# A change to a kernel

A Trainium2 kernel in Tile. Each change is traced through the code before it is run; then its result is given, and at the end why.

## The inputs

From the reference program:

~~~python
D_MODEL = 1024
BATCH = 1
SEQ = 512
DEPTH = 1
GRID_W = 64
HEAD_DIM = 64
A_HEADS = D_MODEL // (2 * HEAD_DIM)
A_KV_HEADS = A_HEADS // 4
A_WINDOW = 128
A_BLOCK = 128
B_HEADS = D_MODEL // (2 * HEAD_DIM)
B_KH_MAX = 8
B_KW = 16
D_FF = 4 * D_MODEL
EPS = 1e-6
A_WIDTH = A_HEADS * HEAD_DIM
A_KV_WIDTH = A_KV_HEADS * HEAD_DIM
B_WIDTH = B_HEADS * HEAD_DIM
IN_WIDTH = A_WIDTH + 2 * A_KV_WIDTH + 3 * B_WIDTH + 2 * D_MODEL
DEPTH_2 = 2
N_Q_HEADS = 8
N_KV_HEADS = 2
GQA_GROUP = N_Q_HEADS // N_KV_HEADS
ATTN_WIDTH = N_Q_HEADS * HEAD_DIM
KV_WIDTH = N_KV_HEADS * HEAD_DIM
N_CONV_GROUPS = 8
CONV_WIDTH = N_CONV_GROUPS * HEAD_DIM
MIX_WIDTH = ATTN_WIDTH + CONV_WIDTH
CONV_K = 3
WINDOW = 128
BLOCK = 128
D_FF_2 = 2816
NORM_EPS = 1e-6
Q_END = ATTN_WIDTH
K_END = Q_END + KV_WIDTH
V_END = K_END + KV_WIDTH
CB_END = V_END + CONV_WIDTH
CC_END = CB_END + CONV_WIDTH
CH_END = CC_END + CONV_WIDTH
IN_WIDTH_2 = CH_END
_drawn_inputs = setup_inputs
def setup_inputs(seed=0):
    out = dict(first_inputs(seed))
    for name, value in second_inputs(seed + 1).items():
        if name != "x":
            out[name + "_2"] = value
    return out
def setup_inputs(seed=0):
    import zlib
    import numpy as np
    out = dict(_drawn_inputs(seed))
    spreads = {}
    factors = {'norm_mix': 5.75,
     'b_gate': 21.407,
     'sink': 8.0,
     'rpb': 4.143,
     'attn_sink_2': 3.43,
     'norm_mlp': 6.297}
    for name, (base, spread) in spreads.items():
        noise = np.random.default_rng([zlib.crc32(name.encode()), seed]).standard_normal(out[name].shape)
        drawn = base * np.exp(spread * noise) if base else spread * noise
        out[name] = __import__('jax').numpy.asarray(drawn.astype(out[name].dtype))
    for name, factor in factors.items():
        out[name] = (out[name] * factor).astype(out[name].dtype)
    return out
~~~

## The kernel

This version passes the check below. Parts that the changes do not touch are left out, as marked.

~~~python
from contextlib import ExitStack
import numpy as np
import concourse.bass as bass
import concourse.tile as tile
from concourse import mybir
from concourse._compat import with_exitstack
F32 = mybir.dt.float32
F32R = mybir.dt.float32r
AF = mybir.ActivationFunctionType
ALU = mybir.AluOpType
PSUM = bass.MemoryType.PSUM
P = 128
S = 512
H = S // 2
D = 1024
KC = D // P
HD = 64
EPS = 1e-6
BIG = 1.0e30
QS = HD ** -0.5
UNIT = 1024
RAW_BUFS = 5
# ... lines 23 to 28 stand in the diff
VEC = {v: i for i, v in enumerate(VEC_NAMES)}
V_BG = 8 * len(VEC_NAMES)
V_CV = V_BG + 16
V_N = V_CV + 24
PRODUCTS = (1, 2, 6, 7, 5, 4, 3)
# ... lines 34 to 46 left out
    ends = np.cumsum(sizes)
    return [list(range(e - n, e)) for e, n in zip(ends, sizes)]
SLICES1 = cut([4, 4, 6, 6, 6, 6])
SLICES2 = cut([4, 6, 6, 6])
# ... lines 51 to 60 stand in the diff
        places, done = 3 * len(ps), 0
        for i, p in enumerate(ps):
            for j, group in enumerate(((1, 2), (6, 7), (5, 4))):
                steps += [("P", p, k) for k in group]
                upto = len(atoms) * (3 * i + j + 1) // places
                steps += atoms[done:upto]
# ... lines 67 to 75 stand in the diff
def pairs2(ms):
    return list(ms)
def _two_heads(base, c):
    a = np.arange(HD)
# ... lines 80 to 82 left out
def weight_plan():
    rows = np.arange(D)
# ... lines 85 to 87 left out
    def tile_(key, arr, layer, r, c, parts=(0, 1)):
        blocks[key] = (arr, layer, r, [c])
        items.extend((key, p) for p in parts)
    for key in MIX1_HEAD + FILL_AB + GB_ORDER:
        kind = key[0]
        if kind in ("pa", "pb"):
            tile_(key, "w_proj_a" if kind == "pa" else "w_proj_b", 0, attn_rows if kind == "pa" else half, _block(0, key[1]))
        elif kind == "qa":
            tile_(key, "w_in", 0, rows, _two_heads(0, key[1]))
# ... lines 97 to 103 stand in the diff
            if step[0] in ("P", "R"):
                key = (name,) + step[:2]
                blocks[key] = (None, layer, rows, ups(step[1]))
                items.append((key, step[2]))
            elif step[0] == "D":
                key = (name, "D", step[1], step[2])
                blocks[key] = (down, layer, np.concatenate([_block(0, k) for k in slices[step[1]]]), [_block(0, step[2])])
                items.append((key, step[3]))
    ffn("mlp", SLICES1, pairs1, lambda m: [("w_up", _block(0, m)), ("w_up", _block(0, m + 1))], "w_down", 0)
    for l in range(2):
        for f in ("ffn1", "ffn2"):
            ffn((l, f), SLICES2, pairs2, lambda m, f=f: [(f"{f}_wg_2", _block(0, m)), (f"{f}_wu_2", _block(0, m))],
                f"{f}_wd_2", l)
            if f == "ffn2":
                break
            for key in MIX2_HEAD + FILL_C:
# ... lines 120 to 126 stand in the diff
        if key in where:
            continue
        arr, layer, r, cols = blocks[key]
        if arr is None:
            where[key] = [(len(units), 0), (len(units) + 1, 0)]
            units += [[(name, layer, r, c)] for name, c in cols]
        else:
            w = len(r)
            last = units[-1] if units else None
            if last and not pair_unit(last, blocks) and sum(len(b[2]) for b in last) + w <= UNIT:
                where[key] = [(len(units) - 1, sum(len(b[2]) for b in last))]
# ... lines 138 to 150 left out
def mask_b():
    out = np.zeros((P, 2, 48), np.float32)
    for v, i in enumerate((0, 3)):
# ... lines 154 to 158 left out
    return out.reshape(P, 2 * 48)
@with_exitstack
def two_blocks(ctx, tc, plan, xT, wstream, vecs, sinks, rpb_g, dists, masks, outT):
# ... lines 162 to 167 stand in the diff
    at_p = ctx.enter_context(tc.tile_pool(name="at", bufs=3))
    sm_p = ctx.enter_context(tc.tile_pool(name="sm", bufs=3))
    acc_p = ctx.enter_context(tc.tile_pool(name="acc", bufs=3, space=PSUM))
    y_p = ctx.enter_context(tc.tile_pool(name="yp", bufs=1, space=PSUM))
    sp_p = ctx.enter_context(tc.tile_pool(name="sp", bufs=2, space=PSUM))
# ... lines 173 to 182 stand in the diff
    ident = cst.tile([P, P], F32, name="ident")
    ones = cst.tile([P, P], F32, name="ones")
    onec = cst.tile([P, 1], F32, name="onec")
    dummy = cst.tile([P, 1], F32, name="dummy")
    epst = cst.tile([P, 1], F32, name="epst")
    dst = cst.tile([P, 640], F32, name="dst")
    msk = cst.tile([P, 2, 48, 1], F32, name="msk")
    snk = cst.tile([P, 3, 8], F32, name="snk")
    nsnk = cst.tile([P, 3, 8], F32, name="nsnk")
    hbg = cst.tile([P, 16], F32, name="hbg")
# ... lines 193 to 198 stand in the diff
        assert len(got) == n, "no free slot"
        for i in got:
# ... lines 201 to 208 stand in the diff
    xl = [slot[2 * n + 1] for n in range(KC)]
    xop = list(zip(xh, xl))
    xs = []
    for i in range(4):
        s = slot[7 * i:7 * i + 7]
        lo, hi = slice(0, H), slice(H, S)
        xs.append({"b11": (s[0][:, lo], s[1][:, lo]), "t1": (s[0][:, hi], s[1][:, hi]),
                   "b21": (s[2][:, lo], s[3][:, lo]), "b22": (s[2][:, hi], s[3][:, hi]),
                   "t2": (s[4][:, lo], s[5][:, lo]), "t3": (s[4][:, hi], s[5][:, hi]),
                   "t4": (s[6][:, lo], s[6][:, hi]), "slots": s})
    st = {"unit": 0, "split": 0, "next": 0, "off": 0}
    raw, ready, live, sums_of, uses, combined = {}, {}, set(), {}, {}, set()
    for key, _ in items:
        for u, _ in where[key]:
# ... lines 223 to 229 left out
        r = raw_p.tile([P, UNIT], F32, tag="raw", name=f"raw{u}")
# ... lines 231 to 233 left out
        raw[u] = r
# ... lines 235 to 238 left out
    def combine(idx):
# ... lines 240 to 242 left out
        key, part = items[idx]
# ... lines 244 to 252 left out
    def split_item(idx):
        key, part = items[idx]
        combine(idx)
        h = wt_p.tile([P, S], F32R, tag="wh", name=f"wh{idx}")
        lo = wt_p.tile([P, S], F32R, tag="wl", name=f"wl{idx}")
# ... lines 258 to 275 left out
        for u, _ in where[key]:
# ... lines 277 to 286 left out
    def split_to(idx):
        oldest = min(live) if live else st["next"]
        idx = min(idx, oldest + RING - 1, len(items) - 1)
        while st["split"] <= idx:
            split_item(st["split"])
            st["split"] += 1
    def item(key, part, ahead=None):
# ... lines 294 to 299 left out
    def done(idx):
        live.discard(idx)
        ready.pop(idx)
    class hid_of:
        def __init__(self, hid, ms):
            self.hid, self.ms = hid, ms
        def __len__(self):
            return len(self.ms)
        def __getitem__(self, k):
            return pair_of(self.hid[self.ms[k]])
    class Tile:
        def __init__(self, key, opnd, pool=None):
# ... lines 312 to 318 stand in the diff
            for kc in order:
                part = 0 if kc < parts_of(self.key, 0)[1] else 1
                for p in range(part + 1):
                    if p not in self.got:
                        self.fetch(p)
                h, lo = ready[self.got[part]]
                k0, k1 = parts_of(self.key, part)
                c = slice((kc - k0) * P, (kc - k0) * P + P)
                hx, lx = self.opnd[kc]
                self.n += 1
                end = self.n == len(self.opnd)
                nc.tensor.matmul(self.ps, h[:, c], hx, start=(self.n == 1), stop=False)
                nc.tensor.matmul(self.ps, h[:, c], lx, start=False, stop=False)
                nc.tensor.matmul(self.ps, lo[:, c], hx, start=False, stop=end)
                self.left[part] -= 1
                if self.left[part] == 0:
                    done(self.got[part])
        def mm_part(self, part):
            k0, k1 = parts_of(self.key, part)
            self.mm(range(k0, k1))
    deferred, evacs, spaced = [], [], []
    def flush():
        todo, deferred[:] = deferred[:], []
        for f in todo:
# ... lines 343 to 354 stand in the diff
        def one():
            held["t"] = Tile(key, opnd)
            held["t"].mm_part(0)
        def two():
# ... lines 359 to 365 stand in the diff
        t0 = Tile(keys[0], opnd)
        t0.mm(order[:n_e])
        t1 = Tile(keys[1], opnd)
        t1.mm(order[:n_e])
        if n_e:
            t0.mm(order[n_e:])
            t1.mm(order[n_e:])
        else:
            for t in (t0, t1):
                t.fetch(0)
                t.fetch(1)
            for kc in order:
                t0.mm([kc])
                t1.mm([kc])
        if after:
            second = after()
            t2 = Tile(keys[2], opnd)
            t2.mm(order[:3])
            second()
            evs[0](t0.ps)
            evs[1](t1.ps)
            t2.mm(order[3:])
            evs[2](t2.ps)
        else:
            evs[0](t0.ps)
            evs[1](t1.ps)
    def ft(name):
        return ft_p.tile([P, S], F32, tag="ft", name=name)
    def big(tag, name):
        return at_p.tile([P, 768], F32, tag=tag, name=name)
    def split_act(src, hi, lo):
        nc.scalar.copy(hi, src)
        nc.vector.tensor_tensor(lo, src, hi.bitcast(F32), ALU.subtract)
    def bank(name, wide=False):
        t = sp_p.tile([P, 1024], F32, tag="sp", name=name)
        return t if wide else t[:, :512]
# ... lines 402 to 420 stand in the diff
        add = squares(n, sqa, "a", adder=adder)
        nc.scalar.activation(xh[n], x[n], AF.Copy, scale=g)
# ... lines 423 to 450 stand in the diff
            nc.scalar.activation(s[2], x[n], AF.Copy, scale=g)
            nc.vector.scalar_tensor_tensor(t.rearrange("p (a q) -> p a q", a=2), x[n][:, None, hi].to_broadcast([P, 2, H]), g,
                                           xg.pop(n - 4).rearrange("p (a q) -> p a q", a=2), ALU.mult, ALU.subtract)
            nc.scalar.copy(s[4], t)
            nc.vector.scalar_tensor_tensor(u[:, lo], x[n][:, lo], g, t[:, lo], ALU.mult, ALU.subtract)
            nc.vector.scalar_tensor_tensor(s[3], x[n], g, s[2].bitcast(F32), ALU.mult, ALU.subtract)
            nc.scalar.copy(s[6][:, lo], u[:, lo])
            nc.vector.tensor_tensor(s[5], t, s[4].bitcast(F32), ALU.subtract)
            add = square()
            nc.vector.tensor_tensor(s[6][:, hi], u[:, lo], s[6][:, lo].bitcast(F32), ALU.subtract)
# ... lines 461 to 468 stand in the diff
            for i in range(4):
# ... lines 470 to 475 stand in the diff
        nc.vector.tensor_tensor(dg.rearrange("p (i t) -> p i t", i=4), ident[:, None, :].to_broadcast([P, 4, P]),
                                v4[:, :, None].to_broadcast([P, 4, P]), ALU.mult)
        return dg
    def spread(dg, sp):
        nc.tensor.matmul(sp, ones, dg, start=True, stop=True)
        return sp
    def make_inv(new_bank=bank, copy=True):
        vp = var_of(new_bank("varp"), "a")
        v4 = sm_p.tile([P, 4], F32, tag="v4", name="v4")
        nc.scalar.activation(v4, vp[:, 0:4], AF.Sqrt, bias=epst)
        nc.vector.reciprocal(v4, v4)
        dg = diagonal(v4)
        def second():
            sp = spread(dg, new_bank("spread"))
            if copy:
                nc.scalar.copy(inv, sp)
            return sp
        return second
    def preload(func):
        nc.scalar.activation(dummy, epst, func)
    def vcols(key):
        o = 8 * VEC[key]
        return vec[:, o:o + 8]
    def make_attention(kind, q, k, v, y, bias_of, sink_idx, band):
        def keys(i):
            return [i + b for b in band if 0 <= i + b < 4]
        state = {}
        def qk(s):
# ... lines 504 to 506 left out
            sp = bank(f"s{kind}{s}", True).rearrange("p (g k) -> p g k", g=2)
# ... lines 508 to 531 left out
        def soft(s):
# ... lines 533 to 539 left out
            def rest():
                if sink_idx is not None:
                    nc.vector.tensor_tensor(den[:, 0:2], den[:, 0:2], mx[:, 6:8], ALU.add)
                nc.vector.reciprocal(den[:, 2:4], den[:, 0:2])
                for g in range(2):
                    nc.vector.tensor_scalar(t[:, g, :n], t[:, g, :n], den[:, 2 + g:3 + g], None, ALU.mult)
            return rest
        def tr(s):
            t, mx, n, ks = state[s]
            pp = bank(f"pt{kind}{s}", True)
            pv = pp.rearrange("p (j g q) -> p j g q", g=2, q=P)
            for j in range(len(ks)):
# ... lines 552 to 558 stand in the diff
            ks = state.pop(s)
            if i == 0:
                evacuate()
                flush()
            vh, vl = v(c)
            if i % 2 == 0:
                state["y"] = bank_y(f"y{kind}{s}").rearrange("p (a g q) -> p a g q", a=2, g=2)
            yp = state["y"]
            last = len(ks) - 1
            for jj, j in enumerate(ks):
# ... lines 569 to 577 stand in the diff
    def run_attention(steps, fillers, needs, head=1):
        n = len(steps)
        slots = n + TR_LAG + 1
        hold = [50, 51]
        assert all(i in free for i in hold)
        free[:] = [i for i in free if i not in hold]
        total = sum(f[1] for f in fillers)
        parts, have, cost = [], set(), [0.0]
        queue = list(fillers)
        def fill():
# ... lines 588 to 594 left out
            have.add(key)
        def fill_to(share, slack):
            while (queue or parts) and cost[0] < total * share - slack:
                fill()
        for _ in range(2 * head):
            fill()
        total -= cost[0]
        cost[0] = 0.0
        for s in range(slots):
# ... lines 604 to 617 stand in the diff
                rest = steps[s][1](steps[s][4])
                split_to(st["next"] + 2)
                rest()
            fill_to((s + 1) / slots, 0.05)
        assert not queue and not parts
        evacuate()
        flush()
        give(hold)
    def scaled(ps, name, scale=1.0):
        t = ft(name)
# ... lines 628 to 632 left out
    def scaled_by_columns(ps, name, scale=1.0):
# ... lines 634 to 638 left out
    def ev_split(ids, scale=1.0, turn=scaled):
        def f(ps):
            split_act(turn(ps, "evs", scale), slot[ids[0]], slot[ids[1]])
        return f
    def ev_v(ids, turn=scaled):
        def f(ps):
            t = turn(ps, "evv")
            def to_tokens():
                vp = bank("vtr")
                for j in range(4):
                    nc.tensor.transpose(vp[:, P * j:P * j + P], t[:, P * j:P * j + P], ident)
                split_act(vp, slot[ids[0]], slot[ids[1]])
            deferred.append(to_tokens)
        return f
    def y_plain(ids, frees, when_done=None):
        def f(c, ip, yp):
            if c not in ids:
                ids[c] = take(2, late=True)
            hi, lo = pair_of(ids[c])
            cs = slice(256 * ip, 256 * ip + 256)
            for g in range(2):
                r = slice(HD * g, HD * g + HD)
                src = yp[r, :, g, :]
                nc.scalar.copy(hi[r, cs].rearrange("p (a q) -> p a q", a=2), src)
                nc.vector.tensor_tensor(lo[r, cs].rearrange("p (a q) -> p a q", a=2), src,
                                        hi[r, cs].rearrange("p (a q) -> p a q", a=2).bitcast(F32), ALU.subtract)
            if ip == 1:
                give(frees(c))
                if c == 3 and when_done is not None:
                    when_done.append(True)
        return f
    def ev_res(n, scale, prepare):
        def f(ps):
            nc.vector.scalar_tensor_tensor(x[n], ps, scale, x[n], ALU.mult, ALU.add)
            if prepare:
                prepare(n)
        return f
# ... lines 676 to 683 left out
    for _ in range(RAW_BUFS - 2):
# ... lines 685 to 698 left out
    ar = list(range(KC))
# ... lines 700 to 710 left out
        def f(ps):
            nc.scalar.activation(mg[n], scaled(ps, "evg"), AF.Tanh, scale=0.5, bias=hbg[:, n:n + 1])
        return f
    def ev_pa(n):
        def f(ps):
            nc.vector.scalar_tensor_tensor(mg[n], mg[n], 1.0, ps, ALU.add, ALU.mult)
# ... lines 717 to 719 left out
        def f(ps):
            gbt[n] = t = scaled(ps, f"gb{n}")
            nc.scalar.activation(t, t, AF.Tanh, scale=0.5, bias=hbg[:, 8 + n:9 + n])
        return f
    def fill(key):
        def make():
# ... lines 726 to 732 left out
            ids = take(2)
# ... lines 734 to 740 left out
        def f(c, i):
            if (kind, c) not in bias_cache:
                bt = big("bias", f"al{kind}{c}").rearrange("p (g k) -> p g k", g=2)
                for g in range(2):
                    nc.vector.tensor_scalar(bt[:, g, :w], dst[:, d0:d0 + w], -(2.0 ** -(c + 4 * g + 1)), None, ALU.mult)
                bias_cache[(kind, c)] = bt
            bt = bias_cache[(kind, c)]
            return bt[:, :, P:] if i == 0 else bt
# ... lines 749 to 755 left out
    def rpb_bias(c, i):
# ... lines 757 to 760 left out
        lo, hi = (P, 384) if i == 0 else (0, 256) if i == 3 else (0, 384)
# ... lines 762 to 783 left out
    give([i for c in range(4) for i in ya[c]])
    mo = [take(2, late=True) for _ in range(KC)]
    def ev_pb(n):
        def f(ps):
            t = gbt.pop(n)
            nc.vector.scalar_tensor_tensor(
                t.rearrange("p (r c) -> p r c", r=8), t.rearrange("p (r c) -> p r c", r=8), 1.0,
                ps.rearrange("p (c r) -> p r c", r=8), ALU.add, ALU.mult)
            nc.vector.tensor_tensor(t, mg[n], t, ALU.add)
            nc.gpsimd.dma_start(x[n], xv[:, n, :])
            split_act(t, slot[mo[n][0]], slot[mo[n][1]])
        return f
    for key in GB_ORDER:
        if key[0] == "gb":
            linear(key, xop, ev_gb(key[1]))
# ... lines 799 to 816 stand in the diff
            key = (name, "P", m)
            if p == 1:
                held[m] = {"X": acc_p.tile([P, S], F32, tag="acc", name=f"X{m}"), "g": ft(f"g{m}"), "u": ft(f"u{m}")}
            d = held[m]
            if p in (2, 7):
                d["YZ"] = bank(f"YZ{m}")[:, :H]
            out = d["YZ"] if p in (2, 7, 4) else d["X"][:, :H]
            idx = item(key, p, 0)
            h, l = ready[idx]
            for k in range(4):
                hx, lx = xs[k][A_OF[p]]
                c = slice(P * k, P * k + P)
                first = k == 0 and p in (1, 2, 7)
# ... lines 830 to 841 left out
            elif p == 7:
                nc.scalar.copy(u[:, hi], out)
            elif p == 5:
                nc.scalar.copy(g[:, hi], out)
                nc.vector.tensor_tensor(u[:, hi], u[:, hi], g[:, hi], ALU.add)
            elif p == 4:
                nc.vector.tensor_tensor(u[:, lo], out, u[:, lo], ALU.add)
            else:
                later.extend(finish(m, g, u, out, hid))
                held.pop(m)
# ... lines 852 to 859 stand in the diff
                s = xs[k]["slots"][2 * (j // 2):]
                c = slice(P * k, P * k + P)
                first, skip = j < 2 and k == 0, j >= 2
                nc.tensor.matmul(ps, h[:, c], s[0], start=first, stop=False, skip_group_check=skip)
                nc.tensor.matmul(ps, h[:, c], s[1], start=False, stop=False, skip_group_check=skip)
                nc.tensor.matmul(ps, l[:, c], s[0], start=False, stop=(k == 3), skip_group_check=skip)
# ... lines 866 to 919 stand in the diff
        def split(k, t):
            hid[k] = take(2, late=True)
            split_act(t, *pair_of(hid[k]))
# ... lines 923 to 938 stand in the diff
        f4 = sm_p.tile([P, 4], F32, tag="f4", name="f4")
        nc.vector.tensor_scalar(v4, vp[:, 4:8], EPS, EPS, ALU.add, ALU.mult)
        nc.vector.tensor_tensor(v4, v4, vp[:, 0:4], ALU.add)
# ... lines 942 to 944 left out
        nc.scalar.activation(f4, vp[:, 4:8], AF.Sqrt, bias=epst)
        def second():
            nc.scalar.copy(inv, spread(dg, bank_y("spread")))
            nc.vector.reciprocal(f4, f4)
            dg2 = diagonal(f4)
            def residual():
                invf = big("bias", "invf")[:, :S]
                nc.scalar.copy(invf, spread(dg2, bank_y("invf")))
                def times(n):
                    return lambda: nc.vector.scalar_tensor_tensor(x[n], x[n], gf[:, n:n + 1], invf, ALU.mult, ALU.mult)
# ... lines 955 to 961 stand in the diff
        cs = [take(2, late=True) for _ in range(4)]
        nc.vector.tensor_tensor(inv2, inv, inv, ALU.mult)
        def tap(j, c):
            o = V_CV + 12 * l + 4 * j + c
            return vec[:, o:o + 1]
        def ev_conv(kind, c):
            def f(ps):
                if kind == "cc":
                    tmp["cc"] = u = ft("cc")
                    nc.vector.tensor_tensor(u, ps, inv2, ALU.mult)
                elif kind == "ch":
                    u = tmp["cc"]
                    nc.vector.tensor_tensor(u, u, ps, ALU.mult)
                    tmp["y"] = yv = ft("cy")
                    nc.scalar.activation(yv, u, AF.Copy, scale=tap(2, c))
                    nc.vector.scalar_tensor_tensor(yv[:, 1:], u[:, :S - 1], tap(1, c), yv[:, 1:], ALU.mult, ALU.add)
                    nc.vector.scalar_tensor_tensor(yv[:, 2:], u[:, :S - 2], tap(0, c), yv[:, 2:], ALU.mult, ALU.add)
                else:
                    b = scaled(ps, "cb")
                    nc.vector.tensor_tensor(b, b, tmp["y"], ALU.mult)
                    split_act(b, *pair_of(cs[c]))
            return f
        def fl(key):
            def make():
                if key[0] == "q":
                    qs[key[1]] = take(2)
# ... lines 988 to 990 left out
        f_c = make_attention(f"c{l}", ids_pair(qs), lambda c: pair_of(ks), lambda c: pair_of(vs),
                             y_plain(ys, lambda c: qs[c] + (ks + vs if c == 3 else [])),
                             alibi(f"c{l}", 384, 256), 1 + l, (-1, 0))
        run_attention([(*f_c, s) for s in range(16)], [fl(k) for k in FILL_C],
# ... lines 995 to 1010 stand in the diff
        (nc.sync if n % 2 else nc.scalar).dma_start(outT[P * n:P * n + P, :], x[n])
    assert st["next"] == len(items)
def kernel(**inputs):
# ... lines 1014 to 1059 left out
~~~

## The check

Each version is built for the chip and then run in the instruction-level simulator with its race detector on. The run must end, and the outputs must be finite and agree with the reference within bounds. A version can fail by a data race, a semaphore race, a deadlock, NaN or inf, wrong values, a read of memory that it has not written, or a refusal by the build. The simulator fills memory that was never written with NaN and refuses most reads of bytes that still belong to an earlier tile. Tile gives a tile its slot at its first write; tiles of one tag take their slots in the order in which the code first writes them, while other ready work may be reordered; a deadlock over slots is found when the kernel is built.

## Change 1, to the kernel above

~~~diff
--- before.py
+++ after.py
@@ -23,6 +23,9 @@
 RING = 7
 AHEAD = 5
 TR_LAG = 2
+NORM = (8, 10)
+ORDER = [0, 1, 4, 2, 5, 3, 6, 7]
+PLAIN = 1
 VEC_NAMES = [("norm_mix", 0), ("norm_mlp", 0), ("norm_final", None),
              ("ffn1_norm_2", 0), ("ffn1_norm_2", 1), ("mix_norm_2", 0), ("mix_norm_2", 1),
              ("ffn2_norm_2", 0), ("ffn2_norm_2", 1), ("final_norm_2", None)]
@@ -51,10 +54,11 @@
 def ffn_order(slices, pairs):
     steps = []
     first = pairs(slices[0])
-    a, b = first[0], first[1]
-    steps += [("R", a, 0), ("R", a, 1), ("R", a, 2), ("norm", 0), ("R", a, 3), ("P", b, 1), ("norm", 1)]
-    steps += [("P", b, k) for k in PRODUCTS[1:]]
-    steps += [("P", p, k) for p in first[2:] for k in PRODUCTS]
+    plain = min(PLAIN, len(first) - 1)
+    todo = [("R", p, j) for p in first[:plain] for j in range(4)]
+    todo += [("P", p, k) for p in first[plain:] for k in PRODUCTS]
+    for i, step in enumerate(todo):
+        steps += [("norm", h) for h in range(2) if NORM[h] == i] + [step]
     for s in range(1, len(slices)):
         ps = pairs(slices[s])
         atoms = [("D", s - 1, n, part) for n in range(KC) for part in range(2)]
@@ -67,9 +71,9 @@
                 done = upto
             steps.append(("P", p, 3))
     s = len(slices) - 1
-    steps += [("D", s, 0, 0), ("D", s, 1, 0)]
-    for n in range(KC):
-        steps += [("D", s, n, 1)] + ([("D", s, n + 2, 0)] if n + 2 < KC else [])
+    steps += [("D", s, n, 0) for n in ORDER[:2]]
+    for i in range(KC):
+        steps += [("D", s, ORDER[i], 1)] + [("D", s, n, 0) for n in ORDER[i + 2:i + 3]]
     return steps
 def pairs1(ms):
     return [ms[i] for i in range(0, len(ms), 2)]
@@ -97,7 +101,7 @@
         else:
             base = {"ka": 512, "va": 640, "qb": 768, "kb": 1280, "vb": 1792, "ga": 2304, "gb": 3328}[kind]
             tile_(key, "w_in", 0, rows, _block(base, key[1] if len(key) > 1 else 0))
-    for n in range(KC):
+    for n in ORDER:
         tile_(("wo", n), "w_out", 0, rows, _block(0, n))
     def ffn(name, slices, pairs, ups, down, layer):
         for step in ffn_order(slices, pairs):
@@ -120,7 +124,7 @@
                 base = {"q": 0, "k": 512, "v": 640, "cb": 768, "cc": 1280, "ch": 1792}[key[0]]
                 tile_((l,) + key, "w_in_2", l, rows, _two_heads(0, key[1]) if key[0] == "q" else
                       _block(base, key[1] if len(key) > 1 else 0))
-            for n in range(KC):
+            for n in ORDER:
                 tile_((l, "wo", n), "w_out_2", l, np.concatenate([attn_rows, 512 + half]), _block(0, n))
     units, where = [], {}
     for key, _ in items:
@@ -162,6 +166,7 @@
     nc = tc.nc
     items, blocks, units, where = plan
     cst = ctx.enter_context(tc.tile_pool(name="cst", bufs=1))
+    slot_p = ctx.enter_context(tc.tile_pool(name="slot", bufs=1))
     raw_p = ctx.enter_context(tc.tile_pool(name="raw", bufs=RAW_BUFS))
     wt_p = ctx.enter_context(tc.tile_pool(name="wt", bufs=RING))
     ft_p = ctx.enter_context(tc.tile_pool(name="ft", bufs=5))
@@ -173,10 +178,13 @@
     ctx.enter_context(tc.manual_schedule())
     xt = cst.tile([P, KC, S], F32, name="xt")
     x = [xt[:, n, :] for n in range(KC)]
-    slot = [cst.tile([P, S], F32R, name=f"r{n}") for n in range(50)]
-    pth = cst.tile([P, 768], F32R, name="pth")
-    ptl = cst.tile([P, 768], F32R, name="ptl")
-    slot += [pth[:, :S], ptl[:, :S]]
+    whole, slot = [None] * 52, [None] * 52
+    def use_slot(i, dtype):
+        whole[i] = slot_p.tile([P, S if i < 50 else 768], dtype, tag=f"r{i}", name=f"r{i}")
+        slot[i] = whole[i][:, :S]
+        return slot[i]
+    for i in range(52):
+        use_slot(i, F32R)
     inv = cst.tile([P, S], F32, name="inv")
     inv2 = cst.tile([P, S], F32, name="inv2")
     vec = cst.tile([P, V_N], F32, name="vec")
@@ -193,6 +201,7 @@
     gfg = cst.tile([P, KC], F32, name="gfg")
     sqa = inv
     free = list(range(16, 52))
+    plain = set()
     def take(n, late=False):
         ids = [i for i in free if i >= 28] if late else list(free)
         got = ids[:n]
@@ -201,8 +210,15 @@
             free.remove(i)
         return got
     def give(ids):
+        for i in ids:
+            if i in plain:
+                plain.remove(i)
+                use_slot(i, F32R)
         free.extend(ids)
         free.sort()
+    def as_f32(i):
+        plain.add(i)
+        return use_slot(i, F32)
     def pair_of(ids):
         return slot[ids[0]], slot[ids[1]]
     xh = [slot[2 * n] for n in range(KC)]
@@ -312,7 +328,8 @@
             self.key, self.opnd, self.n, self.got = key, opnd, 0, {}
             self.left = [b - a for a, b in (parts_of(key, 0), parts_of(key, 1))]
             pool, tag = pool or (acc_p, "acc")
-            self.ps = pool.tile([P, S], F32, tag=tag, name="_".join(str(k) for k in key).replace("(", "").replace(")", ""))
+            name = "_".join(str(k) for k in key).replace("(", "").replace(")", "")
+            self.ps = bank(name) if tag == "sp" else pool.tile([P, S], F32, tag=tag, name=name)
         def fetch(self, part):
             self.got[part] = item(self.key, part)
         def mm(self, order):
@@ -343,12 +360,14 @@
             f()
     def evacuate():
         todo, evacs[:] = evacs[:], []
-        for f in todo:
+        for _, f in todo:
             f()
-    def linear(key, opnd, evac):
-        t = Tile(key, opnd)
+    def linear(key, opnd, evac, pool=None, before=None):
+        t = Tile(key, opnd, pool)
         t.mm(range(len(opnd)))
         flush()
+        if before:
+            before()
         evac(t.ps)
     def halves(key, opnd, evac):
         held = {}
@@ -359,7 +378,7 @@
             held["t"].mm_part(1)
             flush()
             evacuate()
-            evacs.append(lambda: evac(held["t"].ps))
+            evacs.append((key, lambda: evac(held["t"].ps)))
         return [one, two]
     def linear2(keys, opnd, evs, order, late, after=None):
         n_e = len(order) - late
@@ -402,19 +421,32 @@
     def bank_y(name):
         return y_p.tile([P, 512], F32, tag="y", name=name)
     sums, xg = {}, {}
-    def squares(n, acc, key, scale=None, adder=None, apart=False, out=None):
-        sq = acc if n == 0 else ft(f"sq{key}{n}")
+    sq_slots, late_sums = [], []
+    def square_slot():
+        sq_slots.extend(take(1, late=True))
+        return as_f32(sq_slots[-1])
+    def squares(n, acc, key, scale=None, adder=None, apart=KC, alone=False):
+        own = ORDER.index(n) >= apart
+        sq = square_slot() if own else acc if n == 0 else ft(f"sq{key}{n}")
         if scale is None:
             nc.scalar.activation(sq, x[n], AF.Square)
         else:
             nc.scalar.activation(sq, x[n], AF.Square, scale=scale)
+        held = sq_slots[-1:] if own else []
+        def total():
+            sums[key] = [acc]
+            if n:
+                (adder or nc.vector).tensor_tensor(acc, acc, sq, ALU.add)
+            for i in held:
+                sq_slots.remove(i)
+                give([i])
         def add():
-            if n == KC - 1 and apart:
-                sums[key] = (acc, sq)
-                return
-            sums[key] = (acc if out is None else out,)
-            if n:
-                (adder or nc.vector).tensor_tensor(sums[key][0], acc, sq, ALU.add)
+            if own and alone:
+                sums.setdefault(key, []).append(sq)
+            elif own:
+                late_sums.append(total)
+            else:
+                total()
         return add
     def prep(n, gcols, adder=None):
         g = gcols[:, n:n + 1]
@@ -423,28 +455,27 @@
         nc.vector.scalar_tensor_tensor(xl[n], x[n], g, xh[n].bitcast(F32), ALU.mult, ALU.subtract)
         add()
     def prep_last(n, gcols):
-        add = squares(n, sqa, "a", apart=True)
+        add = squares(n, sqa, "a", apart=7, alone=True)
         nc.scalar.activation(x[n], x[n], AF.Copy, scale=gcols[:, n:n + 1])
         add()
     def prep_pairs(n, gcols, second=None):
         g = gcols[:, n:n + 1]
-        d = xs[n % 4]
-        s = d["slots"]
+        s = xs[n % 4]["slots"]
         lo, hi = slice(0, H), slice(H, S)
         def square():
-            return squares(n, sqa, "a", None if second is None else second[:, n:n + 1])
+            return squares(n, sqa, "a", None if second is None else second[:, n:n + 1], apart=4)
         if n < 4:
-            t = big("bias", f"xg{n}")[:, :S] if n < 3 else inv2
-            xg[n] = t
-            u = ft(f"b11_{n}")
-            nc.scalar.activation(u[:, lo], x[n][:, lo], AF.Copy, scale=g)
-            nc.vector.scalar_tensor_tensor(t[:, lo], x[n][:, hi], g, u[:, lo], ALU.mult, ALU.subtract)
-            nc.scalar.copy(s[0][:, lo], u[:, lo])
+            t = big("bias", f"xg{n}")
+            d = t[:, 2 * H:]
+            xg[n] = t[:, :S]
+            nc.scalar.activation(s[0][:, lo], x[n][:, lo], AF.Copy, scale=g)
+            nc.vector.tensor_tensor(d, x[n][:, hi], x[n][:, lo], ALU.subtract)
+            nc.scalar.activation(s[0][:, hi], d, AF.Copy, scale=g)
+            nc.vector.scalar_tensor_tensor(s[1][:, lo], x[n][:, lo], g, s[0][:, lo].bitcast(F32), ALU.mult, ALU.subtract)
+            nc.scalar.activation(t[:, lo], d, AF.Copy, scale=g)
             nc.scalar.activation(t[:, hi], x[n][:, hi], AF.Copy, scale=g)
-            nc.vector.tensor_tensor(s[1][:, lo], u[:, lo], s[0][:, lo].bitcast(F32), ALU.subtract)
-            nc.scalar.copy(s[0][:, hi], t[:, lo])
             add = square()
-            nc.vector.tensor_tensor(s[1][:, hi], t[:, lo], s[0][:, hi].bitcast(F32), ALU.subtract)
+            nc.vector.scalar_tensor_tensor(s[1][:, hi], d, g, s[0][:, hi].bitcast(F32), ALU.mult, ALU.subtract)
         else:
             t = ft(f"t23_{n}")
             u = ft(f"t4_{n}")
@@ -461,8 +492,8 @@
         add()
         if second is not None:
             if n == 0:
-                sums["fp"] = bank_y("sqf")
-            squares(n, sums["fp"], "f", out=ft("sqf") if n == KC - 1 else None)()
+                xg["f"] = square_slot()
+            squares(n, xg["f"], "f", apart=4)()
     def var_of(vp, *keys):
         for m, key in enumerate(keys):
             two = sums.pop(key)
@@ -470,6 +501,9 @@
                 for j, acc in enumerate(two):
                     nc.tensor.matmul(vp[:, 4 * m + i:4 * m + i + 1], acc[:, P * i:P * i + P], onec,
                                      start=(j == 0), stop=(j == len(two) - 1))
+        assert not late_sums
+        give(sq_slots)
+        sq_slots.clear()
         return vp
     def diagonal(v4):
         dg = ft("dg")
@@ -552,7 +586,7 @@
                 for g in range(2):
                     nc.tensor.transpose(pv[:, j, g, :], t[:, g, P * j:P * j + P], ident)
             w = 256 * len(ks)
-            split_act(pp[:, :w], pth[:, :w], ptl[:, :w])
+            split_act(pp[:, :w], whole[50][:, :w], whole[51][:, :w])
             state[s] = ks
         def pv_(s):
             c, i = divmod(s, 4)
@@ -569,9 +603,9 @@
                 blk = slice(P * j, P * j + P)
                 pc = slice(256 * jj, 256 * jj + 256)
                 out = yp[:, i % 2, :, :].rearrange("p g q -> p (g q)")
-                nc.tensor.matmul(out, vh[:, blk], pth[:, pc], start=(jj == 0), stop=False)
-                nc.tensor.matmul(out, vh[:, blk], ptl[:, pc], start=False, stop=False)
-                nc.tensor.matmul(out, vl[:, blk], pth[:, pc], start=False, stop=(jj == last))
+                nc.tensor.matmul(out, vh[:, blk], whole[50][:, pc], start=(jj == 0), stop=False)
+                nc.tensor.matmul(out, vh[:, blk], whole[51][:, pc], start=False, stop=False)
+                nc.tensor.matmul(out, vl[:, blk], whole[50][:, pc], start=False, stop=(jj == last))
             if i % 2 == 1:
                 y(c, i // 2, yp)
         return qk, soft, tr, pv_
@@ -604,14 +638,14 @@
             if s < n:
                 while not set(needs(s)) <= have:
                     fill()
-                if needs(s):
+                if any(key[-len(k):] == k for k in needs(s) for key, _ in evacs):
                     evacuate()
                 steps[s][0](steps[s][4])
             evacuate()
+            fill_to((s + 0.5) / slots, 0.45)
             if s > TR_LAG:
                 k = s - TR_LAG - 1
                 steps[k][3](steps[k][4])
-            fill_to((s + 0.5) / slots, 0.45)
             if TR_LAG <= s < n + TR_LAG:
                 steps[s - TR_LAG][2](steps[s - TR_LAG][4])
             if s < n:
@@ -799,18 +833,15 @@
         else:
             linear(key, ybop, ev_pb(key[1]))
     give([i for c in range(4) for i in yb[c]])
-    def out_linear(prefix, op, order, scale, prepare):
-        keys = [prefix + ("wo", n) for n in range(KC)]
-        linear2(keys[:2], op, [ev_res(0, scale, prepare), ev_res(1, scale, prepare)], order, 1)
-        for n in range(2, KC):
-            linear(keys[n], op, ev_res(n, scale, prepare))
+    LAST_POOL = {ORDER[-2]: (y_p, "y"), ORDER[-1]: (sp_p, "sp")}
+    def out_linear(prefix, op, order, scale, prepare, before):
+        linear2([prefix + ("wo", n) for n in ORDER[:2]], op, [ev_res(n, scale, prepare) for n in ORDER[:2]], order, 1)
+        for n in ORDER[2:]:
+            linear(prefix + ("wo", n), op, ev_res(n, scale, prepare), LAST_POOL.get(n), before if n == ORDER[-1] else None)
         preload(AF.Sqrt)
-    out_linear((), [pair_of(i) for i in mo], ar, 0.5, lambda n: prep_pairs(n, vcols(("norm_mlp", 0))))
-    for i in mo:
-        give(i)
     A_OF = {1: "b11", 2: "b21", 6: "t2", 7: "t3", 5: "t1", 4: "t4", 3: "b22"}
     def feed_forward(name, slices, pairs, start, finish, scale, prepare):
-        held, tiles, hid = {}, {}, {}
+        held, tiles, hid = {"plain": []}, {}, {}
         norm, later = {}, []
         lo, hi = slice(0, H), slice(H, S)
         def product(m, p):
@@ -852,8 +883,12 @@
         def plain(m, j):
             key = (name, "R", m)
             if j == 0:
-                held[m] = [(acc_p.tile([P, S], F32, tag="acc", name=f"R{m}_{i}"), ft(f"r{m}_{i}")) for i in range(2)]
-            ps, t = held[m][j % 2]
+                held[m] = []
+                for i in range(2):
+                    ids = take(1, late=True)
+                    held[m].append((acc_p.tile([P, S], F32, tag="acc", name=f"R{m}_{i}"), as_f32(ids[0]), ids))
+                held["plain"].append(m)
+            ps, t, _ = held[m][j % 2]
             idx = item(key, j, 0)
             h, l = ready[idx]
             for k in range(4):
@@ -866,54 +901,68 @@
             done(idx)
             if j < 2:
                 nc.scalar.copy(t[:, hi], ps[:, lo])
+            else:
+                nc.scalar.copy(t[:, lo], ps[:, lo])
+                nc.vector.tensor_tensor(t[:, hi], ps[:, hi], t[:, hi], ALU.add)
         def plain_end(m):
-            (p0, t0), (p1, t1) = held.pop(m)
-            for ps, t in ((p0, t0), (p1, t1)):
-                nc.vector.tensor_tensor(t[:, hi], ps[:, hi], t[:, hi], ALU.add)
-                nc.scalar.copy(t[:, lo], ps[:, lo])
-            later.extend(finish(m, t0, t1, t0[:, hi], hid))
-        def down(s, n, part):
+            (_, t0, i0), (_, t1, i1) = held.pop(m)
+            later.extend(finish(m, t0, t1, None, hid))
+            later.append(lambda: give(i0 + i1))
+        def down(s, n, part, before):
             assert not spaced
             last = s == len(slices) - 1
-            while part == 1 and not set(slices[s]) <= set(hid):
+            while not set(slices[s] if part else slices[s][:len(slices[s]) // 2]) <= set(hid):
                 later.pop(0)()
             if part == 0:
-                tiles[n] = Tile((name, "D", s, n), hid_of(hid, slices[s]), None if last or n % 2 else (y_p, "y"))
+                pool = (LAST_POOL.get(n) if before else None) if last else None if n % 2 else (y_p, "y")
+                tiles[n] = Tile((name, "D", s, n), hid_of(hid, slices[s]), pool)
             tiles[n].mm_part(part)
             if part == 1:
                 if last and n == 0:
                     preload(AF.Sqrt)
+                if last and n == KC - 1 and before:
+                    before()
                 ev_res(n, scale, prepare if last else None)(tiles.pop(n).ps)
                 if n == KC - 1:
                     for m in slices[s]:
                         give(hid.pop(m))
-        for step in ffn_order(slices, pairs):
-            if step[0] == "P":
-                todo = later[:1]
-                del later[:1]
-                product(*step[1:])
-                for f in todo:
-                    f()
-                split_to(st["next"] - 1 + AHEAD)
-                flush()
-                if spaced:
-                    spaced.pop(0)()
-            elif step[0] == "R":
-                plain(*step[1:])
-                split_to(st["next"] - 1 + AHEAD)
-            elif step[0] == "D":
-                down(*step[1:])
-                if later:
-                    later.pop(0)()
-            elif step[1] == 0:
-                norm["second"] = start()
-            else:
-                norm["second"]()
-                plain_end(pairs(slices[0])[0])
+        def first():
+            plain(pairs(slices[0])[0], 0)
+        def rest(before=None):
+            for step in ffn_order(slices, pairs)[1:]:
+                if step[0] == "P":
+                    todo = later[:1]
+                    del later[:1]
+                    product(*step[1:])
+                    for f in todo:
+                        f()
+                    split_to(st["next"] - 1 + AHEAD)
+                    flush()
+                    if spaced:
+                        spaced.pop(0)()
+                elif step[0] == "R":
+                    plain(*step[1:])
+                    for _ in range(-(-len(late_sums) // (4 - step[2]))) if len(late_sums) else ():
+                        late_sums.pop(0)()
+                    split_to(st["next"] - 1 + AHEAD)
+                elif step[0] == "D":
+                    down(*step[1:], before)
+                    if later:
+                        later.pop(0)()
+                elif step[1] == 0:
+                    norm["second"] = start()
+                else:
+                    norm["second"]()
+                    for m in held["plain"]:
+                        plain_end(m)
+        return first, rest
     def finish_relu(m, g, u, c12, hid):
         lo, hi = slice(0, H), slice(H, S)
-        nc.vector.scalar_tensor_tensor(g[:, hi], c12, 0.0, inv[:, hi], ALU.max, ALU.mult)
-        nc.vector.scalar_tensor_tensor(g[:, lo], g[:, lo], 0.0, inv[:, lo], ALU.max, ALU.mult)
+        if c12 is None:
+            nc.vector.scalar_tensor_tensor(g, g, 0.0, inv, ALU.max, ALU.mult)
+        else:
+            nc.vector.scalar_tensor_tensor(g[:, hi], c12, 0.0, inv[:, hi], ALU.max, ALU.mult)
+            nc.vector.scalar_tensor_tensor(g[:, lo], g[:, lo], 0.0, inv[:, lo], ALU.max, ALU.mult)
         nc.vector.scalar_tensor_tensor(u, u, 0.0, inv, ALU.max, ALU.mult)
         nc.scalar.activation(g, g, AF.Square)
         nc.scalar.activation(u, u, AF.Square)
@@ -923,16 +972,17 @@
         return [lambda: split(m, g), lambda: split(m + 1, u)]
     def finish_silu(m, g, u, c12, hid):
         lo, hi = slice(0, H), slice(H, S)
-        nc.vector.tensor_tensor(g[:, hi], c12, inv[:, hi], ALU.mult)
-        nc.vector.tensor_tensor(g[:, lo], g[:, lo], inv[:, lo], ALU.mult)
+        if c12 is None:
+            nc.vector.tensor_tensor(g, g, inv, ALU.mult)
+        else:
+            nc.vector.tensor_tensor(g[:, hi], c12, inv[:, hi], ALU.mult)
+            nc.vector.tensor_tensor(g[:, lo], g[:, lo], inv[:, lo], ALU.mult)
         nc.vector.tensor_tensor(u, u, inv, ALU.mult)
         def split():
             hid[m] = take(2, late=True)
             split_act(u, *pair_of(hid[m]))
         return [lambda: nc.scalar.activation(g, g, AF.Silu), lambda: nc.vector.tensor_tensor(u, u, g, ALU.mult), split]
     gf = vcols(("norm_final", None))
-    feed_forward("mlp", SLICES1, pairs1, lambda: make_inv(bank_y), finish_relu, 1.0,
-                 lambda n: prep_pairs(n, gfg, gf))
     def boundary_inv():
         vp = var_of(bank_y("varp"), "a", "f")
         v4 = sm_p.tile([P, 4], F32, tag="v4", name="v4")
@@ -955,7 +1005,7 @@
                 spaced.extend(times(n) for n in range(KC))
             deferred.append(residual)
         return second
-    def mix2(l):
+    def mix2(l, before):
         qs, ys, tmp = {0: take(2)}, {}, {}
         ks, vs = take(2), take(2)
         linear2([(l,) + k for k in MIX2_HEAD], xop, [ev_split(qs[0], QS), ev_split(ks), ev_v(vs)], ar, 1, make_inv)
@@ -995,16 +1045,26 @@
                       lambda s: [("q", s // 4)] if s >= 4 else [])
         both = [ys[c] for c in range(4)] + cs
         out_linear((l,), [pair_of(i) for i in both], [4, 5, 6, 7, 0, 1, 2, 3], 1.0,
-                   lambda n: prep_pairs(n, vcols(("ffn2_norm_2", l))))
+                   lambda n: prep_pairs(n, vcols(("ffn2_norm_2", l))), before)
         for i in both:
             give(i)
+    mlp = feed_forward("mlp", SLICES1, pairs1, lambda: make_inv(bank_y), finish_relu, 1.0,
+                       lambda n: prep_pairs(n, gfg, gf))
+    out_linear((), [pair_of(i) for i in mo], ar, 0.5, lambda n: prep_pairs(n, vcols(("norm_mlp", 0))), mlp[0])
+    for i in mo:
+        give(i)
+    rest = mlp[1]
     for l in range(2):
-        feed_forward((l, "ffn1"), SLICES2, pairs2, (lambda: make_inv(bank_y)) if l else boundary_inv, finish_silu, 0.5,
-                     lambda n: prep(n, vcols(("mix_norm_2", l))))
-        mix2(l)
-        feed_forward((l, "ffn2"), SLICES2, pairs2, lambda: make_inv(bank_y), finish_silu, 0.5,
-                     (lambda n: prep_last(n, vcols(("final_norm_2", None)))) if l else
-                     (lambda n: prep_pairs(n, vcols(("ffn1_norm_2", 1)))))
+        ffn1 = feed_forward((l, "ffn1"), SLICES2, pairs2, (lambda: make_inv(bank_y)) if l else boundary_inv, finish_silu,
+                            0.5, lambda n: prep(n, vcols(("mix_norm_2", l))))
+        ffn2 = feed_forward((l, "ffn2"), SLICES2, pairs2, lambda: make_inv(bank_y), finish_silu, 0.5,
+                            (lambda n: prep_last(n, vcols(("final_norm_2", None)))) if l else
+                            (lambda n: prep_pairs(n, vcols(("ffn1_norm_2", 1)))))
+        rest(ffn1[0])
+        ffn1[1]()
+        mix2(l, ffn2[0])
+        rest = ffn2[1]
+    rest()
     last = make_inv(copy=False)()
     for n in range(KC):
         nc.vector.tensor_tensor(x[n], x[n], last, ALU.mult)
~~~

### Trace

1. The hunks, in order.
- Constants: `NORM = (8, 10)`, `ORDER = [0, 1, 4, 2, 5, 3, 6, 7]`, `PLAIN = 1`.
- `ffn_order`: the norm steps move to `todo` indices 8 and 10, and the last slice runs in `ORDER`.
- `weight_plan`: the `wo` tiles follow `ORDER`.
- `slot_p` (bufs=1): one tag `r{i}` per slot. `use_slot`, `as_f32` and `give` make new tiles under that tag.
- `Tile`, `linear`, `evacs`: a pool choice, a `before` hook, keyed entries.
- `squares`, `prep_last`, `prep_pairs`, `var_of`: squares go into taken slots, with `late_sums`. `xg{n}` always uses tag `bias` of `at_p`.
- Attention: `whole[50]` and `whole[51]`, a narrower `evacuate`, and `fill_to` moved earlier.
- `out_linear`, `feed_forward`: `LAST_POOL` (tags `y`, `sp`), a `first`/`rest` split, and `plain` temporaries in slots.
- `finish_*`: a `c12 is None` branch. The driver is rearranged.

2. The tag `bias`. `at_p` has `bufs=3`, and `big(tag, name)` returns `at_p.tile([P, 768], F32, tag=tag, name=name)`. The old line was `big("bias", f"xg{n}")[:, :S] if n < 3 else inv2`, which kept the fourth tile out of the pool. The new line `t = big("bias", f"xg{n}")` serves all four of n = 0..3. Can four be alive at once? Tile `xg{n}` is last read in the `else` branch by `xg.pop(n - 4)`, so it lives from prepare(n) to prepare(n + 4). With prepare called in `ORDER`:

| call | action | alive |
|---|---|---|
| 0 | write xg0 | 1 |
| 1 | write xg1 | 2 |
| 4 | read xg0 | 1 |
| 2 | write xg2 | 2 |
| 5 | read xg1 | 1 |
| 3 | write xg3 | 2 |
| 6, 7 | read xg2, xg3 | 0 |

The peak is 2 of 3, provided every caller follows `ORDER`.

3. The callers. `out_linear` runs `ORDER[:2]` through `linear2` and then `for n in ORDER[2:]`. The last slice issues `("D", s, ORDER[i], 1)` for i = 0..7, and `ev_res` fires at part 1, so both follow `ORDER`. `n == KC - 1` is 7, the last entry of `ORDER`, so `give(hid.pop(m))` still comes last. `invf` takes the fifth `bias` tile in `residual`, after all four `xg` reads. The suspicion of step 2 closes.

4. The values of the new n < 4 branch. `d = t[:, 2 * H:]` is columns 512..767, 256 wide, and holds x_hi − x_lo. `s[0][:, hi]` is the rounded g·d and `s[1][:, hi]` is g·d minus that. `t[:, lo]` is g·d and `t[:, hi]` is g·x_hi. The old `t[:, lo]` was g·x_hi − g·x_lo, equal up to fp32 rounding. Every byte of `xg[n] = t[:, :S]` is written before `xg.pop`. All operands are SBUF tiles on 128 partitions.

5. PSUM in the last slice. The banks are `acc` 3, `y` 1 and `sp` 2×2, eight in all. The steps run D0p0, D1p0, D0p1, D4p0, D1p1, D2p0, D4p1, D5p0, D2p1, D3p0, D5p1, D6p0, D3p1, D7p0, D6p1, D7p1. At most two down tiles are open.
- With `before`, tile 6 sits in `y`, tile 7 in `sp`, and `first` opens `R{m}_0` in `acc` after tile 3 is evacuated.
- Without `before`, the `acc` peak is 2.
- `sums["fp"] = bank_y("sqf")` would have held the single `y` bank against tile 6. It is replaced by `xg["f"] = square_slot()`, which is in SBUF.

6. `before()` runs ahead of the evacuation of n = 7. Does `plain(m, 0)` read anything prepare(7) writes? It reads `xs[k]["slots"][2 * (j // 2):]`, which for j = 0 is s[0] and s[1], written by prepare(0..3), all earlier. Does it need `before` where no pairs exist? `ffn1[1]()` passes none, and its prepare is `prep`. Trips j = 2, 3 read s[2] and s[3], and they come in `rest`, after prepare(7). `ffn_order(...)[1:]` drops ("R", a, 0), which stands first because `NORM` holds no 0.

7. PSUM across the first slice. `todo` for `SLICES1` has pairs [0, 2], so 4 R steps and 7 P steps, indices 0..10. Norm 0 precedes index 8 and norm 1 precedes index 10, which is ("P", 2, 3). `finish` for that product reads `inv` after `norm["second"]()`. For `SLICES2` the first 11 entries have the same shape. Product 1 at index 4 needs an `acc` bank while R0 and R1 exist. They are now read out at j = 2, 3, and a third bank is free in any case. `plain` writes `t[:, hi]` at j < 2 and `t[:, lo]` at j ≥ 2, so `t` is whole before `finish(m, t0, t1, None, hid)` reads it.

8. The `late_sums` drain. With `apart=4`, `ORDER.index(n) >= 4` selects n = 5, 3, 6, 7.
- One key gives 4 entries. The pops at j = 1, 2, 3 are ceil(4/3) = 2, ceil(2/2) = 1 and 1.
- Two keys give 8 entries, popped as 3, 3 and 2.

The list is empty before `assert not late_sums` at index 8. `held = sq_slots[-1:]` is read right after `square_slot()`, so each `total` returns its own slot. `xg["f"]` stays in `sq_slots` until `var_of` gives it back, after its matmuls. In `prep_last`, only n = 7 is `own`, and `sums["a"]` becomes [acc, sq]. `sqa` is `inv`, and its late adds precede the `nc.scalar.copy(inv, ...)` at index 10.

9. Stale handles. `give` re-creates a tile only for ids in `plain`, and those come from `take(1, late=True)`, so i ≥ 28. `xh`, `xl` and `xs` cover slots 0..27 and keep their tiles. `pair_of`, `ev_split` and `whole[50]` look the tile up at the time of use. `[pair_of(i) for i in mo]` is built while `mo` is taken. For a tag `r{i}`, the sequence is F32R, F32, F32R. Each new tile's first write follows the last read of its predecessor in program order, because `give` stands after that read. `give(i0 + i1)` is queued behind the `finish` callbacks. A re-created F32R tile that is next replaced by `as_f32` is never written and so takes no slot. `mg` is defined in lines 700 to 710, which are left out.

10. The count of late slots: 28..51 gives 24.
- First `out_linear`: `mo` takes 16, squares 4 and `plain` 2, for 22.
- `mix2`: `both` takes 16 and the rest 6, for 22.
- MLP last slice: `hid` holds 6 × 2 = 12. `xg["f"]` takes 1, squares for n = 5, 3, 6 take 6, and `first` takes 2, for 21. prepare(7) adds 2 before `hid` is given, for 23.

Earlier slices' `hid` are returned at their D7p1, which precedes these steps. The largest of these counts, 23, fits under 24.

11. `down` now waits at part 0 for the first half of the slice's `hid`. For slice 0 of `SLICES1`, `later` holds the `finish` callbacks of the plain pair and of product 2, drained one per P or D step. A shortfall is popped by the `while`, and every m of the slice has its split queued by then.

12. Attention. `key[-len(k):] == k` matches `(l, "q", 1)` against `("q", 1)`. When a needed key is pending, it is evacuated before `qk`. The earlier `fill_to` can leave an `acc` tile pending, and `halves.two` evacuates before it appends, so there is one pending tile plus one open, under 3. `pv_` at i == 0 calls `evacuate()` and `flush()` before `v(c)`. The `needs` of the first attention lie in left-out lines.

13. Space. `slot_p` holds 50 × 2048 + 2 × 3072 bytes per partition, the same bytes that left `cst`.

14. Weighing. No printed line gives a certain fault. The `bias` tag, the `y` bank, the late slots as counted in step 10 and the item order all close; plan and kernel share `ffn_order` and `ORDER`. The riskiest new access is the F32 tile under a shared `r{i}` tag. It is closed by `use_slot(i, F32R)` in `give`, which stands after the last read. The forecast is a pass.

Verdict before the run: it passes the check (chance of passing: 66 in 100).

### Result

The version passed the check.

## Why change 1 passed

A near version deadlocked:

~~~text
DeadlockException: Deadlock detected!
Tile YZ2_7525 (needed by I-7526, InstMatmult from kernel.py::846) is waiting for a slot of tag 'sp' of pool 'sp' (bufs=2); all of that tag's slots are held by R1_0_7411, R1_1_7412.
Tile raw137_7720 (needed by I-7721, InstDMACopy from kernel.py::237) is waiting for a slot of tag 'raw' of pool 'raw' (bufs=5); all of that tag's slots are held by raw132_7281, raw133_7389, raw134_7391, raw135_7543, raw136_7545.
If the tiles on a line above must be live at the same time, raise bufs= for their tag or give some of them another tag.
  line 1095, in kernel: with tile.TileContext(nc) as tc:
~~~

From that version to this one (the hunks that bear on the fault; 10 others are left out):

~~~diff
--- before.py
+++ after.py
@@ -26,5 +26,5 @@
 NORM = (8, 10)
 ORDER = [0, 1, 4, 2, 5, 3, 6, 7]
-PLAIN = 2
+PLAIN = 1
 VEC_NAMES = [("norm_mix", 0), ("norm_mlp", 0), ("norm_final", None),
              ("ffn1_norm_2", 0), ("ffn1_norm_2", 1), ("mix_norm_2", 0), ("mix_norm_2", 1),
@@ -871,6 +887,5 @@
                 for i in range(2):
                     ids = take(1, late=True)
-                    ps = bank(f"R{m}_{i}") if held["plain"] else acc_p.tile([P, S], F32, tag="acc", name=f"R{m}_{i}")
-                    held[m].append((ps, slot[ids[0]].bitcast(F32), ids))
+                    held[m].append((acc_p.tile([P, S], F32, tag="acc", name=f"R{m}_{i}"), as_f32(ids[0]), ids))
                 held["plain"].append(m)
             ps, t, _ = held[m][j % 2]
@@ -887,10 +902,10 @@
             if j < 2:
                 nc.scalar.copy(t[:, hi], ps[:, lo])
+            else:
+                nc.scalar.copy(t[:, lo], ps[:, lo])
+                nc.vector.tensor_tensor(t[:, hi], ps[:, hi], t[:, hi], ALU.add)
         def plain_end(m):
-            (p0, t0, i0), (p1, t1, i1) = held.pop(m)
-            for ps, t in ((p0, t0), (p1, t1)):
-                nc.vector.tensor_tensor(t[:, hi], ps[:, hi], t[:, hi], ALU.add)
-                nc.scalar.copy(t[:, lo], ps[:, lo])
-            later.extend(finish(m, t0, t1, t0[:, hi], hid))
+            (_, t0, i0), (_, t1, i1) = held.pop(m)
+            later.extend(finish(m, t0, t1, None, hid))
             later.append(lambda: give(i0 + i1))
         def down(s, n, part, before):
~~~

The place at issue is the first slice of `feed_forward`, where PSUM tags have few slots (`sp` 2, `acc` 3). The rule comes from the message and the code: a tile keeps its slot until its last access (here a read), so when all of a tag's slots are held, the last accesses of the holders must not all stand behind a write waiting for the same tag, by data or by the issue order that `tc.manual_schedule()` fixes.

In the near version `PLAIN = 2` gives, for `SLICES2`, R steps at indices 0..7. The second pair took `bank(f"R{m}_{i}")`, so `R1_0` and `R1_1` filled both `sp` slots. Their last reads were in `plain_end`, at norm 1, before index 10. Index 9 is ("P", 2, 2), where `d["YZ"] = bank(f"YZ{m}")` needs a third slot: `YZ2_7525` in the message. The `raw137_7720` wait likely follows from the stalled matmuls. Tile found this while building, so no program reached a chip.

Here `PLAIN = 1` leaves one pair, and `plain` always takes it from `acc_p`, so `sp` is left to `YZ`. The `else` branch, ending in `nc.vector.tensor_tensor(t[:, hi], ps[:, hi], t[:, hi], ALU.add)`, gives each R tile its last read at j = 2, 3, before any product. Either edit alone: not run. The simulator pass settles nothing about the chip.

The trace in hindsight. Step 7 decided it: the R tiles sit in `acc` and "are now read out at j = 2, 3". It did not count the `YZ` tiles against the two `sp` slots, the tag on which the near version stalled, and step 14 ranked the `r{i}` tags as the riskiest access instead. The pops 2, 1, 1 and 3, 3, 2, the eight banks and the slot counts 22, 22 and 23 recount correctly. Steps 9 (`mg`) and 12 (`needs`) rested on left-out lines, and step 10 omits any late slots taken there. The pass settles these doubts for the build and the simulator.

To carry over. When a change moves a PSUM tile to another pool tag or shifts steps in the issue order, list for each tag the first write and last read of every tile by step index. Check that the live count never exceeds `bufs` at the step that writes the next tile.
